# A change to a kernel

A Trainium2 kernel in Tile. Each change is traced through the code before it is run; then its result is given, and at the end why.

## The inputs

From the reference program:

~~~python
D_MODEL = 1024
BATCH = 1
SEQ = 256
DEPTH = 2
HGRN_HEADS = 8
HGRN_EXPAND = 128
HGRN_VDIM = 128
HGRN_KEY_WIDTH = HGRN_HEADS * HGRN_EXPAND
HGRN_VAL_WIDTH = HGRN_HEADS * HGRN_VDIM
HGRN_SCALE = HGRN_EXPAND ** -0.5
CHUNK = 64
F_MIN = 1e-6
CONV_CH = D_MODEL
CONV_K = 3
D_FF = 2816
N_EXPERTS = 8
TOP_K = 2
EPS = 1e-6
N_DENSE = (DEPTH + 1) // 2
N_MOE = DEPTH // 2
IN_SPLITS = (HGRN_KEY_WIDTH, HGRN_KEY_WIDTH, HGRN_VAL_WIDTH, HGRN_VAL_WIDTH,
             CONV_CH, CONV_CH, CONV_CH, D_MODEL, D_MODEL)
IN_WIDTH = sum(IN_SPLITS)
N_BRANCH = 4
BRANCH_W = 256
GM_GROUPS = 4
GM_CHUNK = 128
GM_GD = BRANCH_W // GM_GROUPS
POOL_WINDOWS = (2, 4, 8, 16)
POOL_GD = BRANCH_W // len(POOL_WINDOWS)
ATT_HEADS = 4
ATT_HD = BRANCH_W // ATT_HEADS
IDX_HEADS = 4
IDX_HD = 32
TOPK_MAX = 256
Q_BLOCK = 128
REL_BUCKETS = 32
REL_MAX_DIST = 128
CONV_K_2 = 31
IN_COLS = 2 * BRANCH_W + 4 * BRANCH_W + IDX_HEADS * IDX_HD + IDX_HD + IDX_HEADS + 2 * BRANCH_W + N_BRANCH * D_MODEL
def setup_inputs(seed=0):
    out = dict(first_inputs(seed))
    for name, value in second_inputs(seed + 1).items():
        if name != "x":
            out[name + "_2"] = value
    return out
def setup_inputs(seed=0):
    import zlib
    import numpy as np
    out = dict(_drawn_inputs(seed))
    spreads = {}
    factors = {'lower_bounds': 2.685, 'gm_v_g_2': 3.052, 'conv_ln_b_2': 4.691, 'conv_b_2': 3.182}
    for name, (base, spread) in spreads.items():
        noise = np.random.default_rng([zlib.crc32(name.encode()), seed]).standard_normal(out[name].shape)
        drawn = base * np.exp(spread * noise) if base else spread * noise
        out[name] = __import__('jax').numpy.asarray(drawn.astype(out[name].dtype))
    for name, factor in factors.items():
        out[name] = (out[name] * factor).astype(out[name].dtype)
    return out
~~~

## The kernel

This version passes the check below. Parts that the changes do not touch are left out, as marked.

~~~python
from contextlib import ExitStack, nullcontext
import concourse.bass as bass
import concourse.tile as tile
from concourse import mybir
from concourse.masks import make_identity
F32 = mybir.dt.float32
F32R = mybir.dt.float32r
BF16 = mybir.dt.bfloat16
I32 = mybir.dt.int32
AF = mybir.ActivationFunctionType
ALU = mybir.AluOpType
AX = mybir.AxisListType
PSUM = bass.MemoryType.PSUM
P = 128
D = 1024
S = 256
NT = S // P
KD = D // P
DFF = 2816
KF = DFF // P
NE = 8
EPS = 1e-6
BIG = 1.0e30
NEG1 = -3.0e38
NEG2 = -3.3e38
RAW = 1024
RAW_BUFS = 7
PIECE = 1024
SPLIT_BUFS = 6
SIDE_LATER = 60
SPLIT_SOONER = 0
CHAIN_SOONER = 300
EXTRA = (6, 6, 1, 1, 2, 2, 5, 5, "t4", "t4", "t4", "gain", "gain")
EXTRA_FROM = 9
LAST = 2
FINE = 8
FINE_BY = 2
T0_LATER = 300
def bc(ap, shape):
    return ap.broadcast_to(shape)
class Kernel:
    def __init__(self, tc, ctx, ins, out, stop=None):
# ... lines 43 to 49 left out
        pool = lambda n, b, **k: ctx.enter_context(tc.tile_pool(name=n, bufs=b, **k))
        self.const = pool("const", 1)
        self.ring = pool("ring", 1)
        self.act = pool("act", 1)
        self.tmp = pool("tmp", 1)
        self.ps = pool("ps", 1, space=PSUM)
        self.plan, self.raws, self.pieces, self.fine = [], [], [], set()
        self.hold = None
        self.extra, self.extra_ok, self.extra_n = {}, False, 0
        self.dma_i = self.raw_done = self.split_i = self.next_i = self.freed = 0
        self.raw = {}
        self.parts = {}
    def nm(self, p):
        self.uid += 1
        return f"{p}_{self.uid}"
    def mm_ps(self, shape=(P, 512)):
        return self.ps.tile(list(shape), F32, name=self.nm("mm"), tag="mm", bufs=5)
    def sd_ps(self, shape=(P, 512)):
        return self.ps.tile(list(shape), F32, name=self.nm("sd"), tag="sd", bufs=3)
    def t4(self, shape=(P, 1024), dt=F32):
        return self.tmp.tile(list(shape), dt, name=self.nm("t4"), tag="t4", bufs=3)
    def t2(self, shape=(P, 512), dt=F32):
        return self.tmp.tile(list(shape), dt, name=self.nm("t2"), tag="t2", bufs=4)
    def col(self, n=1):
        return self.tmp.tile([P, 32], F32, name=self.nm("col"), tag="col", bufs=12)[:, :n]
    def arena(self, i, shape, dt=F32):
        return self.act.tile(list(shape), dt, name=self.nm(f"a{i}"), tag=f"a{i}")
    def cst(self, name, shape, dt=F32):
        return self.const.tile(list(shape), dt, name=name)
    def add(self, key, ap):
        _, kt, cols = ap.shape
        step, piece = max(1, RAW // cols), max(1, PIECE // cols)
        first = len(self.pieces)
        for k0 in range(0, kt, step):
            kn = min(step, kt - k0)
            self.raws.append((ap[:, k0:k0 + kn, :], kn, cols))
            for j in range(0, kn, piece):
                self.pieces.append((len(self.raws) - 1, k0 + j, j, min(piece, kn - j), cols, j + piece >= kn))
        self.plan.append((key, first, len(self.pieces)))
    def pump(self, limit=1 << 30):
        nc = self.nc
        while True:
            moved = False
            if self.dma_i >= limit:
                return
            i = self.dma_i
            more = i in self.extra
            if i < len(self.raws) and (self.extra_ok if more else i - self.extra_n < self.raw_done + RAW_BUFS):
                ap, kn, cols = self.raws[i]
                if more:
                    raw = self.extra_raw(self.extra[i])
                    self.extra_n += 1
                else:
                    raw = self.ring.tile([P, RAW], F32, name=self.nm("wr"), tag="wr", bufs=RAW_BUFS)
                nc.sync.dma_start(raw[:, :kn * cols].rearrange("p (k c) -> p k c", c=cols), ap)
                self.raw[self.dma_i] = raw
                self.dma_i += 1
                moved = True
            i = self.split_i
            if i < len(self.pieces) and i < self.freed + SPLIT_BUFS and self.pieces[i][0] < self.dma_i:
                r, k0, j, kn, cols, last = self.pieces[i]
                n = kn * cols
                raw = self.raw[r][:, j * cols:j * cols + n]
                hi = self.ring.tile([P, PIECE], F32R, name=self.nm("wh"), tag="wh", bufs=SPLIT_BUFS)
                lo = self.ring.tile([P, PIECE], F32R, name=self.nm("wl"), tag="wl", bufs=SPLIT_BUFS)
                with self.tc.high_priority(offset=SPLIT_SOONER):
                    m = n // (FINE_BY if i in self.fine else 1)
                    for c in range(0, n, m):
                        nc.scalar.copy(hi[:, c:c + m], raw[:, c:c + m])
                        with self.tc.issue_after(self.hold) if self.hold is not None else nullcontext():
                            nc.vector.tensor_sub(lo[:, c:c + m], raw[:, c:c + m], hi[:, c:c + m].bitcast(F32))
                view = lambda t: t[:, :n].rearrange("p (k c) -> p k c", c=cols)
                self.parts[i] = (k0, kn, view(hi), view(lo))
                self.split_i += 1
                if last:
                    del self.raw[r]
                    self.raw_done += r not in self.extra
                moved = True
            if not moved:
                return
    def extra_raw(self, n):
        kind = EXTRA[n]
        if kind == "t4":
            return self.t4((P, RAW))
        if kind == "gain":
            return self.gain_tile()
        if n == 0 or EXTRA[n - 1] != kind:
            self.extra_tile = self.arena(kind, (P, 2, RAW))
            return self.extra_tile[:, 0, :]
        return self.extra_tile[:, 1, :]
    def take(self, key):
        k, a, b = self.plan[self.next_i]
        assert k == key, (k, key)
        self.next_i += 1
        self.pump()
        assert b <= self.split_i, (key, a, b, self.split_i, self.freed)
        return [self.parts.pop(i) for i in range(a, b)]
    def done(self, n=1):
        self.freed += n
        self.pump()
    def spawn(self, gen, steps=2, later=None):
        self.sides[gen] = (steps, SIDE_LATER if later is None else later)
        return gen
    def tick(self):
        for g in list(self.sides):
            for _ in range(self.sides.get(g, (0, 0))[0]):
                if g in self.sides:
                    self.step(g)
    def step(self, g):
        with self.tc.high_priority(offset=-self.sides[g][1]):
            if next(g, "end") == "end":
                del self.sides[g]
    def finish(self, gen):
        while gen in self.sides:
            self.step(gen)
    def urgent(self):
        return self.tc.high_priority(offset=min(CHAIN_SOONER, self.tc.tile_snap_priority() - self.floor))
    def mm(self, out, l, r, start, stop):
        self.nc.tensor.matmul(out, l, r, start=start, stop=stop)
    def mm3(self, out, l, r, start, stop):
        mm = self.nc.tensor.matmul
        mm(out, l[0], r[0], start=start, stop=False)
        mm(out, l[0], r[1], start=False, stop=False)
        mm(out, l[1], r[0], start=False, stop=stop)
    def split(self, hi, lo, src):
        self.nc.scalar.copy(hi, src)
        self.nc.vector.tensor_sub(lo, src, hi.bitcast(F32))
    def rsqrt(self, out, ms):
        self.nc.gpsimd.tensor_tensor(out, ms, self.mhalf[:, :ms.shape[-1]], ALU.pow)
    def rsqrt_mean(self, ss, n):
        self.nc.vector.tensor_scalar(ss, ss, 1.0 / n, EPS, ALU.mult, ALU.add)
        r = self.col(ss.shape[-1])
        self.rsqrt(r, ss)
        return r
    def mean_sq(self, halves, c=1.0):
        nc = self.nc
        ss = self.col(2)
        junk = self.t2((P, D), BF16)
        for h, src in enumerate(halves):
            nc.scalar.activation(junk[:, h * 512:(h + 1) * 512], src, AF.Square, scale=c / 32.0,
                                 accum_out=ss[:, h:h + 1])
        nc.vector.tensor_scalar(ss[:, 0:1], ss[:, 0:1], ss[:, 1:2], c * c * EPS, ALU.add, ALU.add)
        r = self.col()
        self.rsqrt(r, ss[:, 0:1])
        return r
    def gain_tile(self):
        return self.tmp.tile([P, D], F32, name=self.nm("gain"), tag="gain", bufs=2)
    def gain(self, ap):
        t = self.gain_tile()
        self.nc.gpsimd.dma_start(t, ap.partition_broadcast(P))
        return t
    def prenorm(self, t, gt, out=None):
        nc = self.nc
        sl = [slice(h * 512, h * 512 + 512) for h in range(2)]
        r = self.mean_sq([self.x[:, t, s] for s in sl])
        xs = self.t4() if out is None else out
        for s in sl:
            nc.vector.scalar_tensor_tensor(xs[:, s], self.x[:, t, s], r, gt[:, s], ALU.mult, ALU.mult)
        return xs
    def new_hT(self):
        self.hT = tuple(
            self.act.tile([P, KD, S], F32R, name=self.nm(n), tag=n) for n in ("hhi", "hlo"))
    def put_hT(self, t, xs):
        hi, lo = self.hT
        for h in range(2):
            pt = self.sd_ps((P, 4, P))
            for j in range(4):
                k = h * 4 + j
                self.nc.tensor.transpose(pt[:, j, :], xs[:, k * P:(k + 1) * P], self.ident)
            sl = (slice(None), slice(h * 4, h * 4 + 4), slice(t * P, t * P + P))
            self.split(hi[sl], lo[sl], pt)
    def hT_tok(self, k, t):
        return tuple(h[:, k, t * P:(t + 1) * P] for h in self.hT)
    def hT_all(self, k):
        return tuple(h[:, k, :] for h in self.hT)
    def enter_first(self, gt):
        self.new_hT()
        xs0 = self.prenorm(0, gt)
        self.put_hT(0, xs0)
        xs1 = self.prenorm(1, gt)
        self.pend = lambda: self.put_hT(1, xs1)
    def run_pend(self):
        if self.pend is not None:
            with self.urgent():
                self.pend()
            self.pend = None
    def down(self, key, lhs, nk, post, to_next):
        nch = nk // 2
        last = min(LAST, nch)
        po = [[self.mm_ps(), self.mm_ps()] for _ in range(NT)]
        def part(W, c, t):
            for k0, kn, hi, lo in W:
                for kk in range(kn):
                    k = 2 * c + k0 + kk
                    for h in range(2):
                        sl = slice(h * 512, h * 512 + 512)
                        self.mm3(po[t][h], lhs(k, t), (hi[:, kk, sl], lo[:, kk, sl]), k == 0, k == nk - 1)
        for c in range(nch - last):
            W = self.take(key)
# ... lines 249 to 271 left out
    def norm_next(self, gt):
        st = {}
        def step(i):
            if i == 0:
                st["xs0"] = self.prenorm(0, gt)
            elif i == 1:
                self.new_hT()
                self.put_hT(0, st["xs0"])
            else:
                xs1 = self.prenorm(1, gt)
                self.pend = lambda: self.put_hT(1, xs1)
        return step
    def add_post(self, t, banks):
        for h in range(2):
            xs = self.x[:, t, h * 512:(h + 1) * 512]
            self.nc.vector.tensor_add(xs, xs, banks[h])
    def norm_post(self, pg, scale):
        def post(t, banks):
            nc = self.nc
            tmp = self.t4()
            sl = [slice(h * 512, h * 512 + 512) for h in range(2)]
            r = self.mean_sq(banks, 1.0 / scale)
            for h in range(2):
                nc.vector.tensor_mul(tmp[:, sl[h]], banks[h], pg[:, sl[h]])
            for h in range(2):
                xs = self.x[:, t, sl[h]]
                nc.vector.scalar_tensor_tensor(xs, tmp[:, sl[h]], r, xs, ALU.mult, ALU.add)
        return post
    def proj_fm(self, W, rhs=None, kt=KD):
        rhs = rhs or self.hT_all
        pt = self.mm_ps((P, 2, S))
        for b in range(2):
            for p in W:
                self.fm_piece([(b, pt[:, b, :])], p, rhs, kt)
                if b == 1:
                    self.done()
            if b == 0:
                self.tick()
        return pt
    def fm_piece(self, outs, p, rhs, kt):
        k0, kn, hi, lo = p
        for b, out in outs:
            sl = slice(b * P, (b + 1) * P)
            for kk in range(kn):
                k = k0 + kk
                self.mm3(out, (hi[:, kk, sl], lo[:, kk, sl]), rhs(k), k == 0, k == kt - 1)
    def proj_tm(self, Ws, t):
        pt = self.mm_ps((P, len(Ws), S))
        for j, W in enumerate(Ws):
            for k0, kn, hi, lo in W:
                for kk in range(kn):
                    k = k0 + kk
                    self.mm3(pt[:, j, :], self.hT_tok(k, t), (hi[:, kk, :], lo[:, kk, :]), k == 0, k == KD - 1)
        return pt
    def plan_ffn(self, n, wa, wb, wd):
        wa = wa.rearrange("(k p) n -> p k n", p=P)
        wb = wb.rearrange("(k p) n -> p k n", p=P)
        wd = wd.rearrange("(k p) n -> p k n", p=P)
        for g in range(KF // 2):
            sl = slice(g * S, (g + 1) * S)
            self.add((n, "a", g), wa[:, :, sl])
            self.add((n, "b", g), wb[:, :, sl])
        for g in range(KF // 2):
            self.add((n, "d"), wd[:, 2 * g:2 * g + 2, :])
    def ffn(self, n, post, to_next):
        nc = self.nc
        G = [[self.arena(i + 3 * j, (P, 8, S), F32R) for i in range(3)] for j in range(2)]
        g_at = lambda k: (G[0][k // 8][:, k % 8, :], G[1][k // 8][:, k % 8, :])
        def finish_g(g, gt):
            pass
# ... lines 342 to 353 left out
        def first_g():
            pt = self.sd_ps((P, 2, S))
            for t in range(NT):
                for b in range(2):
                    nc.tensor.transpose(pt[:, b, t * P:(t + 1) * P], gts[t][:, b * P:(b + 1) * P], self.ident)
            hi, lo = G[0][0][:, 0:2, :], G[1][0][:, 0:2, :]
            self.split(hi, lo, pt)
# ... lines 361 to 379 left out
        def lhs(k, t):
            hi, lo = g_at(k)
            return hi[:, t * P:(t + 1) * P], lo[:, t * P:(t + 1) * P]
# ... lines 383 to 398 left out
    def consts(self):
        nc = self.nc
        g = nc.gpsimd
        I = self.ins
# ... lines 403 to 416 left out
        pt = self.sd_ps((P, 2, P))
# ... lines 418 to 445 left out
        def sel(t, pattern, base, cm, op=ALU.is_ge, fill=0.0):
            g.affine_select(out=t, in_=t, pattern=pattern, compare_op=op, fill=fill, base=base,
                            channel_multiplier=cm)
# ... lines 449 to 465 left out
        def grp(c):
            c0 = self.COLS1[c] * D
            for i in range(4):
                self.add((l, c), w[:, :, c0 + i * S:c0 + (i + 1) * S])
        def sq(n):
            v = self.ins[n][l].rearrange("(k p) n -> p k n", p=P)
            for i in range(4):
                self.add((l, n), v[:, :, i * S:(i + 1) * S])
# ... lines 474 to 482 left out
    def mixer(self, l, post, to_next):
        nc = self.nc
        V = self.arena(0, (P, NT, D))
        LF = self.arena(1, (P, 8, S))
# ... lines 487 to 496 left out
        for c in range(4):
            W = self.take((l, "f"))
# ... lines 499 to 509 left out
        for c in range(4):
            W = self.take((l, "q"))
# ... lines 512 to 518 left out
        for c in range(4):
            W = self.take((l, "b"))
# ... lines 521 to 523 left out
        for c in range(4):
            W = self.take((l, "u"))
# ... lines 526 to 530 left out
        for c in range(4):
            W = self.take((l, "c"))
# ... lines 533 to 545 left out
        for c in range(4):
            W = self.take((l, "g"))
# ... lines 548 to 551 left out
        M = self.arena(7, (P, 8, S))
        for c in range(4):
            W = self.take((l, "gb"))
# ... lines 555 to 557 left out
        for c in range(4):
            W = self.take((l, "w_proj_conv"))
# ... lines 560 to 563 left out
        A = self.arena(5, (P, 8, S))
        for c in range(4):
            W = self.take((l, "ga"))
# ... lines 567 to 575 left out
        for c in range(4):
            W = self.take((l, "w_proj_hgrn"))
# ... lines 578 to 586 left out
    def hgrn(self, l, V, LF, Kt, Qt, box):
        nc = self.nc
        mul, sub, add = nc.vector.tensor_mul, nc.vector.tensor_sub, nc.vector.tensor_add
        scale = float(P ** -0.5) * 2.0 ** -20
# ... lines 591 to 594 left out
        for h in range(2):
            hs = slice(4 * h, 4 * h + 4)
            flat = lambda t: t[:, hs, :].rearrange("p h t -> p (h t)")
            L, K, Q = flat(LF), flat(Kt), flat(Qt)
            N = 4 * S
            halves = lambda ap, m: ap.rearrange("p (n a i) -> p n a i", a=2, i=m)
            Sc = self.act.tile([P, 3, 4, P], F32, name=self.nm("Sc"), tag="Sc")
            nc.gpsimd.memset(Sc[:, 0, :, :], 0.0)
            nc.gpsimd.memset(Sc[:, 2, :, :], 0.0)
            def carry(m):
                v = halves(L, m)
                add(v[:, :, 1, :], v[:, :, 1, :], bc(v[:, :, 0, m - 1:m], [P, N // (2 * m), m]))
            for m in (1, 2, 4):
# ... lines 608 to 614 left out
            nc.scalar.activation(qd, dd, AF.Exp)
            nc.scalar.activation(dd, dd, AF.Exp, scale=-1.0)
            yield
            nc.vector.scalar_tensor_tensor(qd, qd, scale, Q, ALU.mult, ALU.mult)
            mul(dd, dd, K)
            yield
            def put(t, pt, mask):
                mk = bc(mask.bitcast(I32).unsqueeze(1), [P, 4, P])
                nc.vector.copy_predicated(Sc[:, 2 * t, :, :], mk, pt)
            for t in range(NT):
                pt = self.sd_ps((P, 4, P))
                for j in range(4):
                    c = slice(j * S + t * P, j * S + (t + 1) * P)
                    self.mm(pt[:, j, :], dd[:, c], qd[:, c], True, True)
                put(t, pt, self.md)
                yield
            hold = None
            for m in (8, 16, 32, 64, 128):
                e = self.t4((P, N))
                ev, lv, kv, qv = (halves(a, m) for a in (e, L, K, Q))
                tot = bc(lv[:, :, 0, m - 1:m], [P, N // (2 * m), m])
                sub(ev[:, :, 0, :], tot, lv[:, :, 0, :])
                nc.scalar.activation(ev[:, :, 1, :], lv[:, :, 1, :], AF.Exp)
                nc.scalar.activation(ev[:, :, 0, :], ev[:, :, 0, :], AF.Exp)
                yield
                nc.vector.scalar_tensor_tensor(ev[:, :, 1, :], ev[:, :, 1, :], scale, qv[:, :, 1, :],
                                               ALU.mult, ALU.mult)
                mul(ev[:, :, 0, :], ev[:, :, 0, :], kv[:, :, 0, :])
                if m < 128:
                    carry(m)
                yield
                if m == 8:
                    for t in range(NT):
                        pt = self.sd_ps((P, 4, P))
                        for j in range(4):
                            c = slice(j * S + t * P, j * S + (t + 1) * P)
                            self.mm(pt[:, j, :], e[:, c], e[:, c], True, True)
                        put(t, pt, self.m8)
                        yield
                elif m == 16:
                    hold = [self.sd_ps((P, 4, P)) for _ in range(NT)]
                    for t in range(NT):
                        for j in range(4):
                            c = slice(j * S + t * P, j * S + (t + 1) * P)
                            self.mm(hold[t][:, j, :], e[:, c], e[:, c], True, True)
                    yield
                elif m in (32, 64):
# ... lines 662 to 670 left out
                    yield
                else:
                    pt = self.sd_ps((P, 4, P))
                    for j in range(4):
# ... lines 675 to 677 left out
                    yield
            while "sg" not in box:
                yield
            for t in range(NT):
                po = self.sd_ps((P, 4, P))
                for j in range(4):
                    v = slice((4 * h + j) * P, (4 * h + j + 1) * P)
                    if t == 0:
                        self.mm(po[:, j, :], Sc[:, 0, j, :], V[:, 0, v], True, True)
                    else:
                        self.mm(po[:, j, :], Sc[:, 1, j, :], V[:, 0, v], True, False)
                        self.mm(po[:, j, :], Sc[:, 2, j, :], V[:, 1, v], False, True)
                yield
                sq = self.t2((P, 4, P))
                nc.scalar.activation(sq, po, AF.Square)
                ss = self.col(4)
                nc.vector.tensor_reduce(ss, sq, AX.X, ALU.add)
                r = self.rsqrt_mean(ss, P * 2.0 ** -40)
                nc.vector.tensor_scalar_mul(r, r, 2.0 ** 20)
                on = self.t2((P, 4, P))
                nc.vector.tensor_mul(on, po, bc(r.unsqueeze(2), [P, 4, P]))
                yield
                pt = self.sd_ps((P, 4, P))
                for j in range(4):
                    nc.tensor.transpose(pt[:, j, :], on[:, j, :], self.ident)
                dst = box["sg"][:, hs, t * P:(t + 1) * P]
                nc.vector.scalar_tensor_tensor(dst, pt, self.gnw[:, l:l + 1], dst, ALU.mult, ALU.mult)
                yield
    MOE_COLS = [(j * 512, 512) for j in range(5)] + [(2560, 256)]
    def plan_moe(self):
        I = self.ins
        m = len(self.raws) + EXTRA_FROM
        if len(self.raws):
            self.extra = {m + i: i for i in range(len(EXTRA))}
        order = self.moe_order()
        for kind, e, j in order:
            c0, n = self.MOE_COLS[j]
            if kind == "up":
                for nm in ("expert_w1", "expert_w3"):
                    v = I[nm][0, e].rearrange("(k p) n -> p k n", p=P)[:, :, c0:c0 + n]
                    self.add(("moe", e, j, nm), v)
            else:
                v = I["expert_w2"][0, e].rearrange("(k p) n -> p k n", p=P)
                self.add(("moe", e, j, "d"), v[:, c0 // P:(c0 + n) // P, :])
    def moe_order(self):
        flat = [(e, j) for e in range(NE) for j in range(len(self.MOE_COLS))]
        order = []
        for i, (e, j) in enumerate(flat):
            order.append(("up", e, j))
            if i:
                order.append(("down",) + flat[i - 1])
        order.append(("down",) + flat[-1])
        return order
    def moe_consts(self):
        nc = self.nc
        t = self.act.tile([P, 7, P], F32, name=self.nm("Sc"), tag="Sc")
        self.rw = t[:, 0, 0:KD * NE].rearrange("p (k e) -> p k e", e=NE)
        nc.gpsimd.dma_start(self.rw, self.ins["router_w"][0].rearrange("(k p) e -> p k e", p=P))
        self.ones = t[:, 1, :]
# ... lines 737 to 742 left out
        nc.gpsimd.iota(self.iota, pattern=[[1, P]], base=0, channel_multiplier=0,
                       allow_small_or_imprecise_dtypes=True)
        self.jlt = t[:, 4, 0:NE * NE].rearrange("p (e j) -> p e j", j=NE)
        nc.gpsimd.memset(self.jlt, 1.0)
        nc.gpsimd.affine_select(out=self.jlt, in_=self.jlt, pattern=[[1, NE], [-1, NE]], compare_op=ALU.is_ge,
                                fill=0.0, base=-1, channel_multiplier=0)
        small = lambda i: t[:, 5, i * 16:(i + 1) * 16].rearrange("p (t e) -> p t e", e=NE)
        self.lg, self.sel, self.gate, self.pos = (small(i) for i in range(4))
        self.rt, self.rs = t[:, 5, 64:64 + NT], t[:, 5, 72:72 + NE]
        self.cnt = self.col().bitcast(I32)
        nc.vector.tensor_mul(self.rw, self.rw, bc(self.moe_g.unsqueeze(2), [P, KD, NE]))
    def moe_enter(self):
        nc = self.nc
        self.moe_consts()
        self.htok = tuple(self.act.tile([P, NT, D], F32R, name=self.nm(n), tag=n) for n in ("hhi", "hlo"))
        xT = self.arena(7, (P, KD, S))
        self.oh = self.arena(4, (P, NT, NE, P), F32R)
        def go(t):
            xs = self.x[:, t, :]
            for h in range(2):
                pt = self.sd_ps((P, 4, P))
                for j in range(4):
                    k = h * 4 + j
                    nc.tensor.transpose(pt[:, j, :], xs[:, k * P:(k + 1) * P], self.ident)
                (nc.vector.tensor_copy if h else nc.scalar.copy)(xT[:, h * 4:h * 4 + 4, t * P:(t + 1) * P], pt)
            for h in range(2):
                sl = slice(h * 512, h * 512 + 512)
                self.split(self.htok[0][:, t, sl], self.htok[1][:, t, sl], xs[:, sl])
            with self.tc.high_priority(offset=0 if t else -T0_LATER):
                pl = self.sd_ps((P, NE))
                for k in range(KD):
                    self.mm(pl, xT[:, k, t * P:(t + 1) * P], self.rw[:, k, :], k == 0, k == KD - 1)
                self.hold = self.route(t, pl).ins
            if t:
# ... lines 777 to 780 left out
    def moe_next(self):
        st = {}
        def step(i):
            if i == 0:
                st["go"] = self.moe_enter()
                st["go"](0)
            elif i == 2:
                st["go"](1)
        return step
    def route(self, t, pl):
        nc = self.nc
        lg, sel = self.lg[:, t, :], self.sel[:, t, :]
        nc.vector.tensor_copy(lg, pl)
        w = (P, NE, NE)
        lj, le = bc(lg.unsqueeze(1), list(w)), bc(lg.unsqueeze(2), list(w))
        gtv, eqv = self.t2(w), self.t2(w)
# ... lines 797 to 800 left out
        nc.vector.tensor_reduce(sel, gtv, AX.X, ALU.add)
        return nc.vector.tensor_scalar(sel, sel, 1.5, None, ALU.is_lt)
    def places(self):
        nc = self.nc
        pp, sel, pos = self.sd_ps((P, NT, NE)), self.sel, self.pos
        self.mm(pp[:, 0, :], self.tri, sel[:, 0, :], True, True)
        self.mm(pp[:, 1, :], self.tri, sel[:, 1, :], True, False)
        self.mm(pp[:, 1, :], self.ones, sel[:, 0, :], False, True)
        nc.vector.tensor_scalar(pos, sel, -1e4, 1e4, ALU.mult, ALU.add)
        nc.vector.tensor_add(pos, pos, pp)
        for e in range(0, NE, 2):
            for t in range(NT):
                nc.vector.tensor_tensor(self.oh[:, t, e:e + 2], bc(self.iota.unsqueeze(1), [P, 2, P]),
                                        bc(pos[:, t, e:e + 2].unsqueeze(2), [P, 2, P]), ALU.is_equal)
    def gates(self):
        nc = self.nc
        lg, sel = self.lg, self.sel
        m1, sm = self.col(NT), self.col(NT)
        nc.vector.tensor_reduce(m1, lg, AX.X, ALU.max)
        nc.vector.tensor_sub(self.gate, lg, bc(m1.unsqueeze(2), [P, NT, NE]))
        for t in range(NT):
            nc.scalar.activation(self.gate[:, t, :], self.gate[:, t, :], AF.Exp, scale=self.rt[:, t:t + 1])
        nc.vector.tensor_mul(self.gate, self.gate, sel)
        nc.vector.tensor_reduce(sm, self.gate, AX.X, ALU.add)
        nc.vector.reciprocal(sm, sm)
        nc.vector.tensor_mul(self.gate, self.gate, bc(sm.unsqueeze(2), [P, NT, NE]))
        pp = self.sd_ps((P, NE))
        self.mm(pp, self.ones, sel[:, 0, :], True, False)
        self.mm(pp, self.ones, sel[:, 1, :], False, True)
        cmax = self.col()
        nc.vector.tensor_reduce(cmax, pp, AX.X, ALU.max)
        nc.vector.tensor_copy(self.cnt, cmax)
        self.most = nc.values_load(self.cnt[0:1, 0:1], min_val=0, max_val=S,
                                   skip_runtime_bounds_check_because="a count of 256 tokens")
    def moe_places(self):
        nc = self.nc
        self.ohT = self.arena(5, (P, NE, S), F32R)
        for e in range(0, NE, 2):
            pt = self.sd_ps((P, 2, S))
            for i in range(2):
                for t in range(NT):
                    nc.tensor.transpose(pt[:, i, t * P:(t + 1) * P], self.oh[:, t, e + i, :].bitcast(F32), self.ident)
            nc.scalar.copy(self.ohT[:, e:e + 2, :], pt)
    def gather(self, q):
        nc = self.nc
        XT = [self.arena((0, 3, 1, 2)[q % 2 * 2 + j], (P, KD, S), F32R) for j in range(2)]
        for k in range(0, KD, 2):
            pt = self.mm_ps((P, 2, S))
            for i in range(2):
                for t in range(NT):
                    for j in range(2):
                        self.mm(pt[:, i, :], self.htok[j][:, t, (k + i) * P:(k + i + 1) * P],
                                self.oh[:, t, 2 * q:2 * q + 2, :].rearrange("p e s -> p (e s)"),
                                t + j == 0, t + j == 2)
            for i in range(2):
                g = self.moe_g[:, k + i:k + i + 1]
                hi, lo = (x[:, k + i, :] for x in XT)
                nc.scalar.activation(hi, pt[:, i, :], AF.Copy, scale=g)
                nc.vector.scalar_tensor_tensor(lo, pt[:, i, :], g, hi.bitcast(F32), ALU.mult, ALU.subtract)
        sl = slice(2 * q, 2 * q + 2)
        self.slots_r([self.oh[:, :, e, :] for e in range(2 * q, 2 * q + 2)], self.rs[:, sl])
        return lambda e, k: tuple(x[:, k, e % 2 * P:(e % 2 + 1) * P] for x in XT)
    def slots_r(self, ohs, out):
        pr = self.sd_ps((P, len(ohs)))
        for i, oh in enumerate(ohs):
            for t in range(NT):
                self.mm(pr[:, i:i + 1], oh[:, t, :].bitcast(F32), self.rt[:, t:t + 1], t == 0, t == NT - 1)
        self.nc.vector.tensor_copy(out, pr)
    def moe(self, nxt):
        nc = self.nc
        self.hold = None
        with self.urgent():
            xt = {0: self.gather(0)}
        gbuf, po, later = {}, {}, []
        gTs = self.arena(7, (P, 2, 2, 4, P), F32R)
        def put_g(e, j, sa, nb):
            pt = self.sd_ps((P, 4, P))
            for b in range(nb):
                nc.tensor.transpose(pt[:, b, :], sa[:, b * P:(b + 1) * P], self.ident)
            gT = gTs[:, j % 2]
            gbuf[(e, j)] = gT[:, 0], gT[:, 1]
            self.split(gT[:, 0, :nb, :], gT[:, 1, :nb, :], pt[:, :nb, :])
        def scatter(e, after=None):
            y = self.arena(6, (P, 2, D), F32R)
            y = [y[:, 0, :], y[:, 1, :]]
            for h in range(2):
                sl = slice(h * 512, h * 512 + 512)
                self.split(y[0][:, sl], y[1][:, sl], po[e][h])
            for t in range(NT):
                for h in range(2):
                    sl = slice(h * 512, h * 512 + 512)
                    pt = self.mm_ps()
                    oh = self.ohT[:, e, t * P:(t + 1) * P]
                    self.mm(pt, oh, y[0][:, sl], True, False)
                    self.mm(pt, oh, y[1][:, sl], False, True)
                    xs = self.x[:, t, sl]
                    nc.vector.scalar_tensor_tensor(xs, pt, self.gate[:, t, e:e + 1], xs, ALU.mult, ALU.add)
                if after is not None:
                    after(t)
        flat = [(e, j) for e in range(NE) for j in range(len(self.MOE_COLS))]
        for kind, e, j in self.moe_order():
            c0, n = self.MOE_COLS[j]
            nb = n // P
            if kind == "up":
                if e % 2 == 1 and j == 3 and e < NE - 1:
                    xt[e // 2 + 1] = self.gather(e // 2 + 1)
                X = xt[e // 2]
                if (e, j) == (NE - 1, 0):
                    after = self.final_norm(nxt)
                pab = []
                for nm in ("expert_w1", "expert_w3"):
                    pt = self.mm_ps((P, 512))
                    pab.append(pt)
                    for k0, kn, hi, lo in self.take(("moe", e, j, nm)):
                        for kk in range(kn):
                            k = k0 + kk
                            self.mm3(pt[:, :n], X(e, k), (hi[:, kk, :], lo[:, kk, :]), k == 0, k == KD - 1)
                        self.done()
                    while later:
                        later.pop(0)()
                    yield
                sa = self.t2((P, 512))
                rs = self.rs[:, e:e + 1]
                nc.scalar.activation(sa[:, :n], pab[0][:, :n], AF.Silu, scale=rs)
                nc.vector.scalar_tensor_tensor(sa[:, :n], pab[1][:, :n], rs, sa[:, :n], ALU.mult, ALU.mult)
                later.append(lambda e=e, j=j, sa=sa, nb=nb: put_g(e, j, sa, nb))
                if e == 0 and j == 3:
                    self.gates()
                    self.moe_places()
            else:
                while (e, j) not in gbuf:
                    later.pop(0)()
                gT = gbuf.pop((e, j))
                if (e, j) == flat[-2]:
                    while later:
                        later.pop(0)()
                    self.moe_rest()
                    self.floor = self.tc.tile_snap_priority() + 1
                if j == 0:
                    po[e] = [self.sd_ps() for _ in range(2)]
                last = j == len(self.MOE_COLS) - 1
                for k0, kn, hi, lo in self.take(("moe", e, j, "d")):
                    for kk in range(kn):
                        k = k0 + kk
                        for h in range(2):
                            sl = slice(h * 512, h * 512 + 512)
                            self.mm3(po[e][h], (gT[0][:, k, :], gT[1][:, k, :]), (hi[:, kk, sl], lo[:, kk, sl]),
                                     j == 0 and k == 0, last and k == nb - 1)
                    self.done()
                yield
                if last and e < NE - 1:
                    later.append(lambda e=e: scatter(e))
        with self.urgent():
            scatter(NE - 1, after)
    def final_norm(self, nxt):
        nc = self.nc
        fin = self.gain(self.ins["final_norm"])
        gt = None if nxt is None else self.gain(self.ins[nxt[0]][nxt[1]])
        sl = [slice(h * 512, h * 512 + 512) for h in range(2)]
        def after(t):
            x = self.x[:, t, :]
            w = self.t4()
            ss, sw = self.col(2), self.col(2)
            junk = self.t2((P, D), BF16)
            for h in range(2):
                nc.scalar.activation(junk[:, sl[h]], x[:, sl[h]], AF.Square, scale=1.0 / 32.0, accum_out=ss[:, h:h + 1])
                nc.vector.tensor_mul(w[:, sl[h]], x[:, sl[h]], fin[:, sl[h]])
            nc.gpsimd.tensor_scalar(ss[:, 0:1], ss[:, 0:1], ss[:, 1:2], EPS, ALU.add, ALU.add)
            r = self.col()
            self.rsqrt(r, ss[:, 0:1])
            if gt is None:
                nc.vector.tensor_scalar_mul(x, w, r)
                return
            for h in range(2):
                nc.scalar.activation(junk[:, sl[h]], w[:, sl[h]], AF.Square, scale=1.0 / 32.0, accum_out=sw[:, h:h + 1])
            nc.gpsimd.tensor_scalar(sw[:, 0:1], sw[:, 0:1], sw[:, 1:2], r, ALU.add, ALU.mult)
            nc.gpsimd.tensor_scalar(sw[:, 0:1], sw[:, 0:1], r, EPS, ALU.mult, ALU.add)
            r2 = self.col()
            self.rsqrt(r2, sw[:, 0:1])
            nc.gpsimd.tensor_tensor(r2, r2, r, ALU.mult)
            xs = self.t4()
            for h in range(2):
                nc.vector.scalar_tensor_tensor(xs[:, sl[h]], w[:, sl[h]], r2, gt[:, sl[h]], ALU.mult, ALU.mult)
            if t == 0:
                self.new_hT()
                self.put_hT(0, xs)
            else:
                self.pend = lambda: self.put_hT(1, xs)
            nc.scalar.activation(x, w, AF.Copy, scale=r)
        return after
    def moe_rest(self):
        nc, I = self.nc, self.ins
        with self.tc.If(self.most > P):
            for e in range(NE):
                oh = self.t2((P, NT, P), F32R)
                pos = self.col(NT)
                nc.vector.tensor_scalar(pos, self.pos[:, :, e], -float(P), None, ALU.add)
                for t in range(NT):
                    nc.vector.tensor_scalar(oh[:, t, :], self.iota, pos[:, t:t + 1], None, ALU.is_equal)
                ohT = self.t2((P, S))
                pt = self.mm_ps((P, S))
                for t in range(NT):
                    nc.tensor.transpose(pt[:, t * P:(t + 1) * P], oh[:, t, :].bitcast(F32), self.ident)
                nc.vector.tensor_copy(ohT, pt)
                xT = self.arena(0, (P, KD, P))
                for k in range(KD):
                    pt = self.mm_ps((P, P))
                    i = 0
                    for j in range(2):
# ... lines 1010 to 1012 left out
                    nc.vector.tensor_scalar_mul(xT[:, k, :], pt, self.moe_g[:, k:k + 1])
                rs = self.col()
                pr = self.mm_ps((P, 1))
                for t in range(NT):
                    self.mm(pr, oh[:, t, :].bitcast(F32), self.rt[:, t:t + 1], t == 0, t == NT - 1)
                nc.vector.tensor_copy(rs, pr)
                gT = [self.arena(1 + i, (P, 11, P)) for i in range(2)]
                for j in range(11):
                    ab = []
                    for i, nm in enumerate(("expert_w1", "expert_w3")):
                        w = self.arena(3 + 3 * i, (P, KD, S))
                        nc.sync.dma_start(w, I[nm][0, e].rearrange("(k p) n -> p k n", p=P)[:, :, j * S:(j + 1) * S])
                        pt = self.mm_ps((P, S))
                        for k in range(KD):
                            self.mm(pt, xT[:, k, :], w[:, k, :], k == 0, k == KD - 1)
                        ab.append(pt)
                    sa = self.t2((P, S))
                    nc.scalar.activation(sa, ab[0], AF.Silu, scale=rs)
                    nc.vector.scalar_tensor_tensor(sa, ab[1], rs, sa, ALU.mult, ALU.mult)
                    pt = self.mm_ps((P, 2, P))
                    for b in range(2):
                        nc.tensor.transpose(pt[:, b, :], sa[:, b * P:(b + 1) * P], self.ident)
                    for b in range(2):
                        k = 2 * j + b
                        nc.vector.tensor_copy(gT[k // 11][:, k % 11, :], pt[:, b, :])
                po = [self.mm_ps() for _ in range(2)]
                w2 = I["expert_w2"][0, e].rearrange("(k p) n -> p k n", p=P)
                for g in range(11):
                    w = self.arena(4, (P, 2, D))
                    nc.sync.dma_start(w, w2[:, 2 * g:2 * g + 2, :])
                    for kk in range(2):
                        k = 2 * g + kk
                        for h in range(2):
                            self.mm(po[h], gT[k // 11][:, k % 11, :], w[:, kk, h * 512:(h + 1) * 512], k == 0,
                                    k == KF - 1)
                y = self.t4((P, D))
                for h in range(2):
                    nc.vector.tensor_copy(y[:, h * 512:(h + 1) * 512], po[h])
                for t in range(NT):
                    for h in range(2):
                        sl = slice(h * 512, (h + 1) * 512)
                        pt = self.mm_ps()
                        self.mm(pt, ohT[:, t * P:(t + 1) * P], y[:, sl], True, True)
                        xs = self.x[:, t, sl]
                        nc.vector.scalar_tensor_tensor(xs, pt, self.gate[:, t, e:e + 1], xs, ALU.mult, ALU.add)
    MIX_ORDER = (1, 0, 3, 2)
    def plan_mix2(self, l):
        I = self.ins
        w = I["w_in_2"][l].rearrange("(k p) n -> p k n", p=P)
        c = lambda key, a, n: self.add((l, key), w[:, :, a:a + n])
        c("gv", 256, 256)
        c("vz", 1280, 256)
# ... lines 1065 to 1071 left out
        def gz(i, c):
            a = 2212 + self.MIX_ORDER[i] * D + c * S
            self.add((l, "gz", i), w[:, :, a:a + S])
# ... lines 1075 to 1086 left out
        nc, g, I = self.nc, self.nc.gpsimd, self.ins
# ... lines 1088 to 1114 left out
        for b, (lo, hi) in edges.items():
# ... lines 1116 to 1136 left out
    def bucket_edges():
        import math
        out = {}
        for n in range(S):
            b = n if n < 16 else min(16 + int(math.log(n / 16) / math.log(8) * 16 + 1e-9), 31)
            lo, _ = out.get(b, (n, n))
            out[b] = (lo, n)
        return out
    def mix2_params(self, l):
        I, g = self.ins, self.nc.gpsimd
# ... lines 1147 to 1171 left out
    def mix2(self, l, post, to_next):
        nc, I = self.nc, self.ins
        g = nc.gpsimd
        B = [self.arena(6, (P, 4, 2, S), F32R), self.arena(5, (P, 4, 2, S), F32R)]
        br = lambda n: (B[0][:, n], B[1][:, n])
        vg, vz, wsT, wsn4, hc, pwb, vgain, lng, lnb, gmb2 = self.mix2_par
        A1 = self.act.tile([P, 6, S], F32, name=self.nm("Sc"), tag="Sc")
# ... lines 1179 to 1189 left out
        W = self.take((l, "qk"))
        pt = self.mm_ps((P, 2, S))
# ... lines 1192 to 1206 left out
        W = self.take((l, "qz"))
        pt = self.proj_fm(W)
# ... lines 1209 to 1212 left out
        W = self.take((l, "kz"))
        pt = self.proj_fm(W)
# ... lines 1215 to 1217 left out
        W = self.take((l, "ca"))
        pt = self.proj_fm(W)
        nc.scalar.copy(hc[:, :, 30:286], pt)
        yield
        W = self.take((l, "cg"))
        pt = self.proj_fm(W)
# ... lines 1224 to 1227 left out
        W = self.take((l, "u"))
        pt = self.proj_fm(W)
        nc.scalar.activation(uT, pt, AF.Gelu_apprx_tanh)
        yield
        W = self.take((l, "pz"))
        pt = self.proj_fm(W)
# ... lines 1234 to 1240 left out
        Y = self.arena(4, (P, 8, S))
        gates = [Y, self.arena(1, (P, 8, S))]
        def gate(i, c, dst):
            pg = self.proj_fm(self.take((l, "gz", i)))
            nc.scalar.activation(dst, pg, AF.Sigmoid)
        def branch(i, c, gt):
            n = self.MIX_ORDER[i]
            if c == 0:
                self.finish(jobs[n])
            b = br(n)
            pb = self.proj_fm(self.take((l, "wb", i)), lambda k: (b[0][:, k, :], b[1][:, k, :]), 2)
            nc.vector.tensor_mul(gt, gt, pb)
            if i:
                y = Y[:, 2 * c:2 * c + 2, :]
                nc.vector.tensor_add(y, y, gt)
# ... lines 1256 to 1292 left out
        pt = self.sd_ps((P, 4, P))
# ... lines 1294 to 1302 left out
        pt = self.sd_ps((P, 2, S))
# ... lines 1304 to 1338 left out
        pt = self.sd_ps((P, 2, S))
# ... lines 1340 to 1359 left out
        pt = self.sd_ps((P, NT, S))
# ... lines 1361 to 1380 left out
        pt = self.sd_ps((P, 2, S))
# ... lines 1382 to 1391 left out
        pt = self.sd_ps((P, 2, S))
# ... lines 1393 to 1434 left out
    def att_rest(self, first, l, att, out):
# ... lines 1436 to 1439 left out
        po = self.sd_ps((P, 2, S))
        for t in (1, 0):
# ... lines 1442 to 1444 left out
            R = self.R[:, :, S - n:]
# ... lines 1446 to 1481 left out
    def run(self, gen):
        for _ in gen:
            self.tick()
    def build(self):
        I = self.ins
        self.pend = self.hook = self.hold = None
        self.floor = 0
# ... lines 1489 to 1523 left out
        for i, (kind, l, _, pg, sc) in enumerate(stages):
# ... lines 1525 to 1550 left out
                    def hook(first=nl == 0 or i == 0, nl=nl):
                        if first:
                            self.consts2()
                        self.mix2_params(nl)
# ... lines 1555 to 1559 left out
_INS = [
# ... lines 1561 to 1567 left out
_OUTS = [((1, S, D), "float32")]
def kernel(**inputs):
# ... lines 1570 to 1576 left out
    for name in _INS:
        a = _np.ascontiguousarray(inputs[name])
        arrays[f"in_{name}_dram"] = a
        args[name] = nc.dram_tensor(f"in_{name}_dram", a.shape, _mybir.dt.from_np(a.dtype),
                                    kind="ExternalInput").ap()
    outs = [nc.dram_tensor(f"out_{i}_dram", shape, _mybir.dt.from_np(_np.dtype(dtype)), kind="ExternalOutput").ap()
# ... lines 1583 to 1590 left out
~~~

## The check

Each version is built for the chip and then run in the instruction-level simulator with its race detector on. The run must end, and the outputs must be finite and agree with the reference within bounds. A version can fail by a data race, a semaphore race, a deadlock, NaN or inf, wrong values, a read of memory that it has not written, or a refusal by the build. The simulator fills memory that was never written with NaN and refuses most reads of bytes that still belong to an earlier tile. Tile gives a tile its slot at its first write; tiles of one tag take their slots in the order in which the code first writes them, while other ready work may be reordered; a deadlock over slots is found when the kernel is built. The race detector takes semaphore waits and drains, with what follows from them, as order. Queue order serves between TensorE's matmuls and transposes, except in the row-tile case below; on another engine it does not order a compute instruction's write after an earlier compute instruction's read, whatever the distance. It also counts as data races, when nothing orders them, two engines on one PSUM bank and 32-partition quadrant, reads included; two matmuls from different row tiles of one tiling mode into one bank and quadrant; and two Pool instructions in which different Q7 cores both read or both write the same 16 partitions, the cores being counted from each operand's start partition. A wait on an engine's compute instruction covers its earlier compute instructions. Most reads of SBUF or PSUM bytes last written under another tensor's name are refused, padding included.

## Change 1, to the kernel above

~~~diff
--- before.py
+++ after.py
@@ -144,6 +144,14 @@
         self.pump()
         assert b <= self.split_i, (key, a, b, self.split_i, self.freed)
         return [self.parts.pop(i) for i in range(a, b)]
+    def stream(self, key):
+        k, a, b = self.plan[self.next_i]
+        assert k == key, (k, key)
+        self.next_i += 1
+        for i in range(a, b):
+            self.pump()
+            assert i < self.split_i, (key, i, self.split_i, self.freed)
+            yield self.parts.pop(i)
     def done(self, n=1):
         self.freed += n
         self.pump()
@@ -703,7 +711,7 @@
                 dst = box["sg"][:, hs, t * P:(t + 1) * P]
                 nc.vector.scalar_tensor_tensor(dst, pt, self.gnw[:, l:l + 1], dst, ALU.mult, ALU.mult)
                 yield
-    MOE_COLS = [(j * 512, 512) for j in range(5)] + [(2560, 256)]
+    MOE_COLS = [(0, 1024), (1024, 1024), (2048, 768)]
     def plan_moe(self):
         I = self.ins
         m = len(self.raws) + EXTRA_FROM
@@ -871,21 +879,23 @@
         self.hold = None
         with self.urgent():
             xt = {0: self.gather(0)}
-        gbuf, po, later = {}, {}, []
-        gTs = self.arena(7, (P, 2, 2, 4, P), F32R)
-        def put_g(e, j, sa, nb):
+        po, ys, later = {}, {}, []
+        gT = self.arena(7, (P, 2, 8, P), F32R)
+        gT_of = lambda e, j: gT_last if (e, j) == flat[-1] else gT
+        def put_g(e, j, sa, b0, nb):
             pt = self.sd_ps((P, 4, P))
             for b in range(nb):
                 nc.tensor.transpose(pt[:, b, :], sa[:, b * P:(b + 1) * P], self.ident)
-            gT = gTs[:, j % 2]
-            gbuf[(e, j)] = gT[:, 0], gT[:, 1]
-            self.split(gT[:, 0, :nb, :], gT[:, 1, :nb, :], pt[:, :nb, :])
-        def scatter(e, after=None):
+            g = gT_of(e, j)
+            self.split(g[:, 0, b0:b0 + nb, :], g[:, 1, b0:b0 + nb, :], pt[:, :nb, :])
+        def ready(e):
             y = self.arena(6, (P, 2, D), F32R)
-            y = [y[:, 0, :], y[:, 1, :]]
+            ys[e] = [y[:, 0, :], y[:, 1, :]]
             for h in range(2):
                 sl = slice(h * 512, h * 512 + 512)
-                self.split(y[0][:, sl], y[1][:, sl], po[e][h])
+                self.split(ys[e][0][:, sl], ys[e][1][:, sl], po[e][h])
+        def scatter(e, after=None):
+            y = ys.pop(e)
             for t in range(NT):
                 for h in range(2):
                     sl = slice(h * 512, h * 512 + 512)
@@ -902,55 +912,60 @@
             c0, n = self.MOE_COLS[j]
             nb = n // P
             if kind == "up":
-                if e % 2 == 1 and j == 3 and e < NE - 1:
+                if e % 2 == 1 and j == 1 and e < NE - 1:
                     xt[e // 2 + 1] = self.gather(e // 2 + 1)
                 X = xt[e // 2]
                 if (e, j) == (NE - 1, 0):
                     after = self.final_norm(nxt)
-                pab = []
+                halves = [(h, min(512, n - h)) for h in range(0, n, 512)]
+                rs = self.rs[:, e:e + 1]
+                sas = [self.t2((P, 512)) for _ in halves]
                 for nm in ("expert_w1", "expert_w3"):
-                    pt = self.mm_ps((P, 512))
-                    pab.append(pt)
-                    for k0, kn, hi, lo in self.take(("moe", e, j, nm)):
+                    pts = [self.mm_ps((P, 512)) for _ in halves]
+                    for k0, kn, hi, lo in self.stream(("moe", e, j, nm)):
                         for kk in range(kn):
                             k = k0 + kk
-                            self.mm3(pt[:, :n], X(e, k), (hi[:, kk, :], lo[:, kk, :]), k == 0, k == KD - 1)
+                            for pt, (h, w) in zip(pts, halves):
+                                sl = slice(h, h + w)
+                                self.mm3(pt[:, :w], X(e, k), (hi[:, kk, sl], lo[:, kk, sl]), k == 0, k == KD - 1)
                         self.done()
-                    while later:
-                        later.pop(0)()
+                        if k0 in (2, 5) and later:
+                            later.pop(0)()
+                    for sa, pt, (h, w) in zip(sas, pts, halves):
+                        if nm == "expert_w1":
+                            nc.scalar.activation(sa[:, :w], pt[:, :w], AF.Silu, scale=rs)
+                        else:
+                            nc.vector.scalar_tensor_tensor(sa[:, :w], pt[:, :w], rs, sa[:, :w], ALU.mult, ALU.mult)
+                            later.append(lambda e=e, j=j, sa=sa, h=h, w=w: put_g(e, j, sa, h // P, w // P))
                     yield
-                sa = self.t2((P, 512))
-                rs = self.rs[:, e:e + 1]
-                nc.scalar.activation(sa[:, :n], pab[0][:, :n], AF.Silu, scale=rs)
-                nc.vector.scalar_tensor_tensor(sa[:, :n], pab[1][:, :n], rs, sa[:, :n], ALU.mult, ALU.mult)
-                later.append(lambda e=e, j=j, sa=sa, nb=nb: put_g(e, j, sa, nb))
-                if e == 0 and j == 3:
+                if e == 0 and j == 1:
                     self.gates()
                     self.moe_places()
             else:
-                while (e, j) not in gbuf:
-                    later.pop(0)()
-                gT = gbuf.pop((e, j))
                 if (e, j) == flat[-2]:
+                    self.moe_rest()
+                    self.floor = self.tc.tile_snap_priority() + 1
+                    gT_last = self.arena(0, (P, 2, 8, P), F32R)
                     while later:
                         later.pop(0)()
-                    self.moe_rest()
-                    self.floor = self.tc.tile_snap_priority() + 1
+                g = gT_of(e, j)
                 if j == 0:
                     po[e] = [self.sd_ps() for _ in range(2)]
                 last = j == len(self.MOE_COLS) - 1
-                for k0, kn, hi, lo in self.take(("moe", e, j, "d")):
+                for k0, kn, hi, lo in self.stream(("moe", e, j, "d")):
                     for kk in range(kn):
                         k = k0 + kk
                         for h in range(2):
                             sl = slice(h * 512, h * 512 + 512)
-                            self.mm3(po[e][h], (gT[0][:, k, :], gT[1][:, k, :]), (hi[:, kk, sl], lo[:, kk, sl]),
+                            self.mm3(po[e][h], (g[:, 0, k, :], g[:, 1, k, :]), (hi[:, kk, sl], lo[:, kk, sl]),
                                      j == 0 and k == 0, last and k == nb - 1)
                     self.done()
                 yield
                 if last and e < NE - 1:
+                    later.append(lambda e=e: ready(e))
                     later.append(lambda e=e: scatter(e))
         with self.urgent():
+            ready(NE - 1)
             scatter(NE - 1, after)
     def final_norm(self, nxt):
         nc = self.nc
~~~

### Trace

1. The hunks in order.
- `stream`: a generator that hands out weight pieces one at a time; tags wr, wh, wl.
- `MOE_COLS`: three column groups per expert (1024, 1024, 768); alters `plan_moe`, `moe_order`, `flat`.
- Head of `moe`: one `gT` of shape (P, 2, 8, P) on tag a7; `put_g` takes `b0`; `ready` is split from `scatter` (a6); new name `gT_last` on a0.
- "up" branch: two `sas` (t2, 4 slots), two `pts` per matrix (mm, 5 slots); `later` popped at `k0 in (2, 5)`; gather and gates move to `j == 1`.
- "down" branch: `moe_rest()` now precedes the drain of `later`; the `gbuf` wait is gone.
- Tail: `ready(NE - 1)` before the last `scatter`.

2. Pieces. With cols 1024 or 768, `step` and `piece` are 1: eight pieces per up matrix, `k0` 0..7; down has 8, 8, 6. After each `done()` `freed` has risen by one, so piece i is split before it is yielded; the assert holds with `SPLIT_BUFS` 6. `k0` meets 2 and 5 once each: four pops per up group. For n = 768 the halves are (0, 512) and (512, 256), so `b0 + nb` is 6 = `nb`. Sizes: `gT` is 2·8·128·4 = 8 KiB, as `gTs` was; `gT_last` 8 KiB equals the XT tile on a0. No growth.

3. Does the single `gT` hold the right group? Order: up(0,0), up(0,1), down(0,0), up(0,2), down(0,1), up(1,0), down(0,2), up(1,1), down(1,0).
- up(0,0) queues two `put_g(0,0)`; w1 of up(0,1) pops both; down(0,0) reads them.
- up(0,2) pops `put_g(0,1)`; up(1,0) pops `put_g(0,2)`.
- down(0,2) appends `ready(0)`, `scatter(0)` behind `put_g(1,0)` twice; up(1,1) pops all four, two in w1 and two in w3.
Each down group finds its own values, written after the previous down group's reads in program order, and Tile orders that overwrite. At the end up(7,2) pops `put_g(7,1)`, down(7,1) reads `gT`, and `put_g(7,2)` goes to `gT_last`. The values agree.

4. PSUM on ordinary trips. Tag mm: in w3 of up(1,1), two `pts` plus the previous two (released by the Silu) and `scatter`'s rotating tile fit five. `gather` at up(1,1) precedes the `pts`. Tag sd (3): `po[0]` holds two slots from down(0,0) until `ready(0)`. `slots_r` and `put_g` rotate through the third. `po[1]` is first written at down(1,0), after `ready(0)`. `gates` and `moe_places` at (0,1) come before `po[0]`. Each `pts` tile is its own bank with `start` at k == 0. No cycle here.

5. Arenas. `gather(1)` at up(1,1) writes a1, a2 (`(0, 3, 1, 2)[2 + j]`), `gather(2)` at up(3,1) writes a0, a3, whose earlier tiles were last read in up(1,2); `gather(3)` at up(5,1) writes a1, a2. `extra_raw` tiles: extras are raws m..m+12, that is w3(0,0) and the first six of w1(0,1), on a6, a6, a1, a1, a2, a2, a5, a5, t4, gain. All are consumed by up(0,1) w1, before `ohT` (a5, after up(0,1)), `gather(1)` and `ready(0)`. The setting of `extra_ok` is left out. The printed order is consistent.

6. Tag t2 on ordinary trips. In up(e,1): the two `sas` of the previous group wait for `put_g` in w1; the new two are first written after w1's loop. At most four, in practice two or three live. `final_norm` only loads gains at (7,0); `junk` is allocated at the tail. `sas` are read only over `[:, :w]`, as written.

7. The moved `moe_rest()`. At down(7,1) (`flat[-2]`), `later` holds the two `put_g(7,2)`. Before the change the drain came first, so no `sa` was alive across `with self.tc.If(self.most > P)`. Now both `sas` of up(7,2) are written before the block and read after it: two of the four t2 slots are held throughout. Inside, per expert:
- `oh = self.t2(...)`: read by the transposes, by the `xT` loop (partly left out) and by `pr`; last printed read is before the `j` loop.
- `ohT = self.t2((P, S))`: alive until the final `self.mm(pt, ohT[...], y[:, sl], ...)`.
- `sa = self.t2((P, S))`: eleven per expert.
Do three names fit two free slots? `oh` and `ohT` take both. The first `sa` needs `oh` released; `oh`'s readers write `xT` (a0) and `pr` (mm), neither needs t2, so it is released, and each `sa` reuses that slot after its transposes. For e+1, `oh` takes the last `sa`'s slot and `ohT` waits for the earlier `ohT`, whose readers need t4, mm and `gate` only. With allocation from a free pool and releases inside the block, two slots suffice, exactly.

8. Other tags across the block. a0: XT of `gather(2)` was last read in up(5,2); `xT` inside is free to take it; `gT_last` comes after the block, which explains the move. a1, a2: the XT of `gather(3)` was last read in up(7,2), before the block. a3, a4 (`oh`, last read in `gather(3)`), a6 (`y` of expert 6, read by `scatter(6)` popped in up(7,1)): all released. a7 and a5 stay alive and are not requested inside. `po[7]` holds two sd slots, but the printed block uses only `mm_ps`; the `pts` of up(7,2) are read by the Silu and the vector multiply before the block, so all five mm slots are free. After the block, `put_g(7,2)` takes the third sd slot, which its split releases without waiting on `po[7]`.

9. Tag col (12, rotating). `self.cnt = self.col()` is read in `gates`; `rs` is a view of the Sc tile, written by `slots_r` in the gather that precedes its use: experts 2, 3 at up(1,1), before up(2,0). `self.gate` and `ohT` are written after up(0,1), before `scatter(0)` in up(1,1). `gT_last` is bound before the first `gT_of(7,2)`; `gT_of(7,1)` returns `gT`.

10. Operands. Silu reads one PSUM input; `scalar_tensor_tensor` has one PSUM tensor, a pointer scalar and an SBUF tensor, all from partition 0. Moving widths are 512 or 256. Popped `scatter` matmuls interleave with the open groups but write other banks, so their `start` clears no foreign bits; the Trainium skill, "PSUM — Partial Sum Buffer", limits that clearing to the output's bank. Arithmetic order over k is unchanged.

11. Weighing. No stale read, wrong index or space growth appears. The riskiest place is t2 across the `If` block: two `sas` held, leaving two slots for `oh`, `ohT` and `sa`. It closes on `self.mm(pr, oh[:, t, :].bitcast(F32), ...)`, the last printed read of `oh`, which precedes the first inner `sa`. There is no margin, and a slot deadlock at build is the failure if the block needs one slot more; the printed lines do not show that need. A pass is forecast.

Verdict before the run: it passes the check (chance of passing: 62 in 100).

### Result

The version deadlocked.

~~~text
DeadlockException: Deadlock detected!
Tile gain_3959_20596 (needed by I-20597, InstDMACopy from kernel.py::207) is waiting for a slot of tag 'gain' of pool 'tmp' (bufs=2); all of that tag's slots are held by gain_2864_15648, gain_2865_15650.
Tile t2_3083_16490 (needed by I-16489, BassTileConditionalBlock from kernel.py::1008) is waiting for a slot of tag 't2' of pool 'tmp' (bufs=4); only 1 of that tag's slots is held (by t2_3028_16274), but this control-flow block can't start until as many are free as its body uses.
Tile sd_3893_20330 (needed by I-20331, InstMatmult from kernel.py::888) is waiting for a slot of tag 'sd' of pool 'ps' (bufs=3); all of that tag's slots are held by sd_3001_16175, sd_3002_16176, sd_3892_20323.
Tile wh_3918_20437 (needed by I-20439, InstTensorCopy from kernel.py::118) is waiting for a slot of tag 'wh' of pool 'ring' (bufs=6); all of that tag's slots are held by wh_3900_20365, wh_3903_20377, wh_3906_20389, wh_3909_20401, wh_3912_20413, wh_3915_20425.
Tile wr_3920_20443 (needed by I-20444, InstDMACopy from kernel.py::104) is waiting for a slot of tag 'wr' of pool 'ring' (bufs=7); all of that tag's slots are held by wr_3899_20357, wr_3902_20369, wr_3905_20381, wr_3908_20393, wr_3911_20405, wr_3914_20417, wr_3917_20429.
If the tiles on a line above must be live at the same time, raise bufs= for their tag or give some of them another tag.
  line 1599, in kernel: with _tile.TileContext(nc) as tc:
~~~

## Trying a fix

The `t2` line is the root: the conditional block needs more than the three free slots of four, because `t2_3028_16274` is held. By the uid count that is the second `sa` of up(7,2). `moe_rest()` now precedes the drain of `later`. The first `put_g` ran its transposes and freed its `sa`, but its split writes `gT_last` on a0, behind the block's own `xT` on a0. So `sd_3892_20323` stays held beside `po[7]` (3001, 3002), `sd_3893_20330` cannot start, and the block waits for the second `sa`. The gain, wh and wr lines follow. The drain must precede the block, with `gT_last` outside the block's tags. Moving the block's `xT` to a4 supplies that: its `w` on a4 comes only after `xT` is read.

~~~diff
--- before.py
+++ after.py
@@ -944,9 +944,9 @@
             else:
                 if (e, j) == flat[-2]:
-                    self.moe_rest()
-                    self.floor = self.tc.tile_snap_priority() + 1
                     gT_last = self.arena(0, (P, 2, 8, P), F32R)
                     while later:
                         later.pop(0)()
+                    self.moe_rest()
+                    self.floor = self.tc.tile_snap_priority() + 1
                 g = gT_of(e, j)
                 if j == 0:
@@ -1018,5 +1018,5 @@
                     nc.tensor.transpose(pt[:, t * P:(t + 1) * P], oh[:, t, :].bitcast(F32), self.ident)
                 nc.vector.tensor_copy(ohT, pt)
-                xT = self.arena(0, (P, KD, P))
+                xT = self.arena(4, (P, KD, P))
                 for k in range(KD):
                     pt = self.mm_ps((P, P))
~~~

Both `sas` are released before the block, and a0 has been free since up(5,2), so each split can release the third sd slot. Inside the block a4 alternates between `xT` and the `expert_w2` tiles, never both live; `xT` takes 4 KiB of an 8 KiB slot, so space does not grow. `gT_last` lives across the block on a tag the block's printed lines no longer request. What remains is a fault elsewhere that the deadlock hid. Chance of passing: 86 in 100.

The patched version passed the check.

The run confirms the pair of hunks: the build finds an order and the outputs agree. It was not run on a chip, and neither hunk was tested alone. The try's "The drain must precede the block" says more than the message shows: the first `put_g` could transpose ahead of the block, so taking `xT` off a0 might have been enough. The patch cures the fault for the check. It gives up the drain after the block. With `xT` and the `expert_w2` tiles on one slot, an expert's first `w2` load must wait for the last read of `xT`. No other printed place needs mending.

## Why change 1 failed

The deciding rule comes from the message: a control-flow block "can't start until as many are free as its body uses". The body of `moe_rest` asks for 13 t2 tiles per expert (`oh`, `ohT`, eleven `sa`). Since three free slots were not enough, it needs all four. The original kernel ran `while later: later.pop(0)()` directly before `self.moe_rest()`, with two buffers in `gTs`, so no `sa` was alive when the block started.

On a chip. The build stops while the instructions are being ordered, so no program exists and nothing reaches a chip.

The trace in hindsight. Step 7 found the place but closed it wrongly: "With allocation from a free pool and releases inside the block, two slots suffice, exactly." It counted peak liveness inside the body and assumed that the block takes slots one at a time, while the block must find its slots free on entry. Step 7's "two of the four t2 slots are held throughout" is also false: the message shows one held, since the first `put_g` could transpose ahead of the block.

Step 8 is false in "After the block, `put_g(7,2)` takes the third sd slot": the first `put_g` takes it while the block has not started. Its split indeed does not wait on `po[7]`, but `gT_last` on a0 stands behind the block's `xT`. Step 11 repeats both errors of step 7 in "two `sas` held, leaving two slots" and in "It closes on" the last read of `oh`. In step 5 the extras cover only the last seven raws of w3(0,0), which does not affect the result.

To carry over. When a change moves deferred work across a `tc.If` block, list every tag that the body allocates and check that the slots the body cycles through are free on entry: a tile written before the block whose last reader depends on the block takes one away.
